# A change to a kernel

A Trainium2 kernel in raw Bass. Each change is traced through the code before it is run; then its result is given, and at the end why.

## The inputs

From the reference program:

~~~python
D_MODEL = 1024
BATCH = 1
SEQ = 512
DEPTH = 2
HEAD_DIM = 64
N_DIFF = 4
DIFF_V = 2 * HEAD_DIM
N_FOX = 8
N_SB = 8
N_BRANCH = 3
D_FF = 2816
Q_BLOCK = 128
EPS = 1e-6
SUBLN_EPS = 1e-5
A_QK = N_DIFF * 2 * HEAD_DIM
W_A = N_DIFF * DIFF_V
W_B = N_FOX * HEAD_DIM
W_C = N_SB * HEAD_DIM
IN_SIZES = (A_QK, A_QK, W_A, W_B, W_B, W_B, N_FOX, W_C, W_C, W_C, N_BRANCH * D_MODEL)
N_IN = 9 * 512 + N_FOX + N_BRANCH * D_MODEL
kernel_name = "hybrid_diff_fox_stickbreak_macaron"
_drawn_inputs = setup_inputs
def setup_inputs(seed: int = 0) -> dict:
    key = jax.random.key(seed)
    ks = jax.random.split(key, 24)
    f32 = jnp.float32
    def nrm(k, shape, fan_in):
        return jax.random.normal(k, shape, f32) * fan_in ** -0.5
    def gain(k, shape):
        return 1.0 + 0.05 * jax.random.normal(k, shape, f32)
    return {
        "x": jax.random.normal(ks[0], (BATCH, SEQ, D_MODEL), f32),
        "ffn1_norm": gain(ks[1], (DEPTH, D_MODEL)),
        "ffn1_w1": nrm(ks[2], (DEPTH, D_MODEL, D_FF), D_MODEL),
        "ffn1_w3": nrm(ks[3], (DEPTH, D_MODEL, D_FF), D_MODEL),
        "ffn1_w2": nrm(ks[4], (DEPTH, D_FF, D_MODEL), D_FF),
        "mix_norm": gain(ks[5], (DEPTH, D_MODEL)),
        "w_in": nrm(ks[6], (DEPTH, D_MODEL, N_IN), D_MODEL),
        "forget_bias": jax.random.uniform(ks[7], (DEPTH, N_FOX), f32, 1.0, 4.0),
        "diff_lq1": 0.1 * jax.random.normal(ks[8], (DEPTH, HEAD_DIM), f32),
        "diff_lk1": 0.1 * jax.random.normal(ks[9], (DEPTH, HEAD_DIM), f32),
        "diff_lq2": 0.1 * jax.random.normal(ks[10], (DEPTH, HEAD_DIM), f32),
        "diff_lk2": 0.1 * jax.random.normal(ks[11], (DEPTH, HEAD_DIM), f32),
        "diff_subln": gain(ks[12], (DEPTH, DIFF_V)),
        "proj_a": nrm(ks[13], (DEPTH, W_A, D_MODEL), W_A),
        "proj_b": nrm(ks[14], (DEPTH, W_B, D_MODEL), W_B),
        "proj_c": nrm(ks[15], (DEPTH, W_C, D_MODEL), W_C),
        "w_out": nrm(ks[16], (DEPTH, D_MODEL, D_MODEL), D_MODEL),
        "ffn2_norm": gain(ks[17], (DEPTH, D_MODEL)),
        "ffn2_w1": nrm(ks[18], (DEPTH, D_MODEL, D_FF), D_MODEL),
        "ffn2_w3": nrm(ks[19], (DEPTH, D_MODEL, D_FF), D_MODEL),
        "ffn2_w2": nrm(ks[20], (DEPTH, D_FF, D_MODEL), D_FF),
        "final_norm": gain(ks[21], (D_MODEL,)),
    }
def setup_inputs(seed=0):
    import zlib
    import numpy as np
    out = dict(_drawn_inputs(seed))
    spreads = {}
    factors = {'diff_lq1': 3.531, 'diff_lk2': 3.203}
    for name, (base, spread) in spreads.items():
        noise = np.random.default_rng([zlib.crc32(name.encode()), seed]).standard_normal(out[name].shape)
        drawn = base * np.exp(spread * noise) if base else spread * noise
        out[name] = __import__('jax').numpy.asarray(drawn.astype(out[name].dtype))
    for name, factor in factors.items():
        out[name] = (out[name] * factor).astype(out[name].dtype)
    return out
~~~

## The kernel

This version passes the check below. Parts that the changes do not touch are left out, as marked.

~~~python
from contextlib import ExitStack, contextmanager
import math
import numpy as np
import concourse.bass as bass
from concourse import mybir
F32 = mybir.dt.float32
F32R = mybir.dt.float32r
BF16 = mybir.dt.bfloat16
F16 = mybir.dt.float16
ACT = mybir.ActivationFunctionType
ALU = mybir.AluOpType
AX_X = mybir.AxisListType.X
P = 128
D_MODEL, SEQ, DEPTH, D_FF = 1024, 512, 2, 2816
# ... lines 15 to 17 left out
ND = D_MODEL // P
NF = D_FF // P
NQ = SEQ // P
NT = 4
# ... lines 22 to 24 left out
UNIT = 8
SLOTS = 3
QK_TILES = 18
# ... lines 28 to 32 left out
LAYER_UNITS = 2 * (FFN_A_UNITS + W2_UNITS * ND) + HEAD_UNITS * NT + TAIL_UNITS * ND // 2 + OUT_UNITS
N_UNITS = DEPTH * LAYER_UNITS
assert LAYER_UNITS % SLOTS == 0 and FFN_A_UNITS % SLOTS == 0 and OUT_UNITS % SLOTS == 0
Q_OFF = [P * i * (i + 1) // 2 for i in range(NQ)]
K_OFF = [P * (j * NQ - j * (j - 1) // 2) for j in range(NQ)]
TRI = P * NQ * (NQ + 1) // 2
PT_OFF = K_OFF[:-1] + [K_OFF[-1] + P]
PT_SIZE = TRI + P
# ... lines 41 to 43 left out
GAINS = 3 * DEPTH + 1
P_GAIN = 0
P_SUBLN = P_GAIN + GAINS * ND
P_FB = P_SUBLN + DEPTH
P_WF = P_FB + DEPTH
P_END = P_WF + DEPTH * ND * N_FOX
# ... lines 50 to 59 left out
class Counts:
# ... lines 61 to 67 left out
    def value(self, sem, ahead=0):
# ... lines 69 to 71 left out
    def skip(self, sem, n=1):
        self.more[sem] += n
    def next(self, sem, n=1):
        self.more[sem] += n
        return self.value(sem)
    def peek(self, sem, n=1):
# ... lines 78 to 88 left out
    def turns(self, first, last):
        self.fold()
        with self.eng.Fori(first, last) as i:
            self.read()
            yield i
            self.fold()
        self.read()
def trunk(nc, x, stream, params, lambdas, const, const_r, const_b, out):
    ctx = ExitStack()
    with ctx:
        def sb(name, cols, dt=F32):
            return ctx.enter_context(nc.sbuf_tensor(name, [P, cols], dt))
        O_HI, O_LO = 0, 3 * NT * SEQ
        QK = 2 * O_LO
        PT_HI = QK + QK_TILES * SEQ
        PT_LO = PT_HI + PT_SIZE
        AREA = PT_LO + PT_SIZE
# ... lines 106 to 114 left out
        area = sb("area", AREA, F32R)
# ... lines 116 to 129 left out
        def g_hi(f):
            return area[:, f * 2 * SEQ:f * 2 * SEQ + SEQ]
        def g_lo(f):
            return area[:, f * 2 * SEQ + SEQ:(f + 1) * 2 * SEQ]
        def half(hd):
            return slice(hd * HEAD, (hd + 1) * HEAD)
        def qk_tile(n):
            return area[:, QK + n * SEQ:QK + (n + 1) * SEQ]
# ... lines 138 to 141 left out
        def q_rest(branch, hd):
            return qk_tile(16 + hd if branch == 2 else branch * 8 + 4 + hd)
        def k_bias(branch, hd):
            return qk_tile(branch * 8 + 6 + hd)
        run_rounded = q_rest(0, 0)
        def val(branch, part):
            at = V_AT[branch] + part * (V_AT[branch + 1] - V_AT[branch]) // 2
            return v_area[:, at:at + (V_AT[branch + 1] - V_AT[branch]) // 2]
        def val_block(branch, head, part, j):
            at = j * P if branch == 0 else j * 3 * HEAD + head * HEAD
            return val(branch, part)[:, at:at + P]
        def tile(k):
            return scratch[:, k * SEQ:(k + 1) * SEQ]
        def first_square(d):
            return (tile(4), tile(6), bias_l[:], rstd[:])[d % 4]
        prob = [scratch[:, 2 * SEQ:2 * SEQ + TRI], scratch[:, 2 * SEQ + TRI:2 * SEQ + 2 * TRI]]
        acc = tile(7)
        ps = ctx.enter_context(nc.psum_tensor("ps", [P, 8, SEQ], F32))
        AUX, OB, SB0 = 2, 3, 4
        def slot(w, k, b=0):
            return w[:, (k * UNIT + b) * P:(k * UNIT + b + 1) * P]
        def stick_bank(j):
            spare = P if j == NQ - 1 else 0
            return ps[:, SB0 + j, spare:spare + (NQ - j) * P]
        def sem(name):
            return ctx.enter_context(nc.semaphore(name))
        x_landed = [sem(f"x_landed{k}") for k in range(2)]
        small_landed = sem("small_landed")
        const_set = sem("const_set")
        landed = [sem(f"landed{k}") for k in range(SLOTS)]
        w_hi_set = sem("w_hi_set")
        w_set = sem("w_set")
        unit_done = sem("unit_done")
# ... lines 175 to 180 stand in the diff
        u_hi_set = sem("u_hi_set")
        u_set = sem("u_set")
        ms_set = sem("ms_set")
        rstd_set = sem("rstd_set")
        gate_in = sem("gate_in")
        gate_out = sem("gate_out")
        up_set = sem("up_set")
        hid_set = sem("hid_set")
        g_hi_set = sem("g_hi_set")
        g_set = sem("g_set")
        lam_in = sem("lam_in")
        lam_out = sem("lam_out")
        wf_hi_set = sem("wf_hi_set")
        wf_set = sem("wf_set")
        forget_mm = sem("forget_mm")
        forget_in = sem("forget_in")
        forget_out = sem("forget_out")
        staged = sem("staged")
        qk_hi_set = sem("qk_hi_set")
        qk_set = sem("qk_set")
        turned = sem("turned")
# ... lines 202 to 222 left out
        tail_read = sem("tail_read")
        m_mid = sem("m_mid")
        m_hi_set = sem("m_hi_set")
        m_set = sem("m_set")
# ... lines 227 to 230 left out
        def _(sp):
            half = ND * SEQ // 2
            sp.dma_start(par[:], params).then_inc(x_landed[0], 16)
            sp.dma_start(cst[:], const).then_inc(x_landed[0], 16)
            sp.dma_start(h[:, 0:half], x[:, 0:half]).then_inc(x_landed[0], 16)
            counts = Counts(sp, [w_set])
            def load(unit, k):
                sp.dma_start(w_raw[:, k * UNIT * P:(k + 1) * UNIT * P], stream[unit, :, :]).then_inc(landed[k], 16)
            load(0, 0)
            sp.dma_start(h[:, half:], x[:, half:]).then_inc(x_landed[1], 16)
            load(1, 1)
            load(2, 2)
            sp.dma_start(scratch[:, 0:ROUNDED * P], const_r).then_inc(small_landed, 16)
            sp.dma_start(scratch[:, 1024:1024 + 2 * SEQ], const_b).then_inc(small_landed, 16)
            sp.dma_start(scratch[:, 5 * SEQ:6 * SEQ], lambdas).then_inc(small_landed, 16)
            with counts.turns(0, N_UNITS // SLOTS) as i:
                for k in range(SLOTS):
                    sp.wait_ge(w_set, counts.next(w_set))
                    sp.dma_start(w_raw[:, k * UNIT * P:(k + 1) * UNIT * P],
                                 stream[bass.ds(i * SLOTS + SLOTS + k, 1), :, :].rearrange("a p n -> p (a n)")
                                 ).then_inc(landed[k], 16)
            for d in range(ND):
                sp.wait_ge(y_set, d + 1)
                sp.dma_start(out[:, d * SEQ:(d + 1) * SEQ], tile(d)).then_inc(stored, 16)
            sp.wait_ge(stored, 16 * ND)
            for k in range(SLOTS):
                sp.wait_ge(landed[k], 16 * (N_UNITS // SLOTS + 1))
# ... lines 258 to 268 stand in the diff
                return pe.matmul(dst, lo, x_hi, start=False, stop=stop, **kw)
            def u(k):
                return u_hi[:, k * SEQ:(k + 1) * SEQ], u_lo[:, k * SEQ:(k + 1) * SEQ]
            def u_unit(bank, k, part=(0, UNIT), first=False):
                if part[0] == 0:
                    pe.wait_ge(w_set, c.next(w_set))
                for b in range(*part):
                    if first:
                        pe.wait_ge(u_set, c.next(u_set))
                    last = three(ps[:, bank, :], slot(w_hi, k, b), slot(w_lo, k, b), *u(b),
                                 start=b == 0, stop=b == UNIT - 1)
                return last
            def sum_of_squares():
                pe.wait_ge(acc_set, c.next(acc_set, ND))
                pe.matmul(ps[:, 7, :], ones, acc, start=True, stop=True).then_inc(ms_set, 1)
            def ffn():
                pe.wait_ge(up_set, c.next(up_set))
                u_unit(0, 0, first=True).then_inc(unit_done, 1)
                sum_of_squares()
                u_unit(1, 1).then_inc(unit_done, 2)
                c.skip(w_set)
                with c.turns(0, NF // 3) as _i:
# ... lines 291 to 296 left out
                with c.turns(0, ND // 2) as _i:
                    for d in range(2):
                        pe.wait_ge(h_set, c.next(h_set))
                        for k in range(W2_UNITS):
                            pe.wait_ge(w_set, c.next(w_set))
                            for b in range(min(UNIT, NF - k * UNIT)):
# ... lines 303 to 307 left out
                                last = three(ps[:, 6 + d, :], slot(w_hi, k, b), slot(w_lo, k, b),
                                             g_hi(f), g_lo(f), start=f == 0, stop=f == NF - 1)
                            last.then_inc(unit_done, 1)
                c.skip(g_set, NF)
            def forget():
                pe.wait_ge(const_set, 2)
                pe.wait_ge(wf_set, c.next(wf_set))
                for k in range(ND):
                    at = PT_HI + k * P
                    last = three(ps[:, AUX, :], area[:, at:at + P], area[:, at + ND * P:at + ND * P + P], *u(k),
                                 start=k == 0, stop=k == ND - 1)
                last.then_inc(forget_mm, 1)
                pe.wait_ge(rstd_set, c.next(rstd_set))
            def scores(branch, hd):
                for i in range(NQ):
                    pe.matmul(ps[:, SB0 + i, i * P:(i + 1) * P], ident_b, causal_b, start=True, stop=True)
                for i in range(NQ):
# ... lines 325 to 328 left out
                    pe.matmul(dst, q_rest(branch, hd)[:, m], k_bias(branch, hd)[:, 0:n], start=False, stop=True,
                              skip_group_check=True).then_inc(score_set, 1)
            def turn_probs(buf):
                for i in range(NQ):
                    pe.wait_ge(prob_set, c.next(prob_set))
                    for j in range(i + 1):
                        at = Q_OFF[i] + j * P
                        last = pe.transpose(ps[:, SB0 + j, (i - j) * P:(i - j + 1) * P], prob[buf][:, at:at + P], ident)
                last.then_inc(probs_turned, 1)
            def turn_values(st):
                for j in range(NQ):
                    last = pe.transpose(ps[:, AUX, j * P:(j + 1) * P], tile(st)[:, j * P:(j + 1) * P], ident)
                last.then_inc(turned, 1)
            def wide_keys(j):
                n = max(WIDE, (NQ - j) * P)
                end = PT_OFF[j] + (NQ - j) * P
                return n, area[:, PT_HI + end - n:PT_HI + end], area[:, PT_LO + end - n:PT_LO + end]
            def weighted(branch, head, first, final):
# ... lines 347 to 349 left out
                for j in range(NQ):
# ... lines 351 to 353 left out
                    last = three(ps[:, OB, SEQ - n:SEQ], v_hi, v_lo, w_hi_j, w_lo_j,
                                 start=first and j == 0, stop=final and j == NQ - 1)
                if final:
                    last.then_inc(o_mm, 1)
            def stick_scores(hd):
# ... lines 359 to 361 left out
                for j in range(NQ):
# ... lines 363 to 366 left out
                    pe.matmul(dst, k[:, m], q_rest(2, hd)[:, SEQ - n:], start=False, stop=True,
                              skip_group_check=True).then_inc(score_set, 1)
            def stick_sums():
                for i in range(NQ):
                    pe.wait_ge(pt_set, c.next(pt_set))
                    n, *parts = wide_keys(i)
                    for j in range(i + 1):
                        width = max(WIDE, (NQ - j) * P)
                        for part in parts:
                            last = pe.matmul(ps[:, SB0 + j, width - n:width], negtri_r if i == j else negones_r,
                                             part, start=False, stop=i == NQ - 1, skip_group_check=True)
                        if i == NQ - 1:
                            last.then_inc(stick_set, 1)
            def diff_norm(bank=AUX):
                pe.wait_ge(o_sq, c.next(o_sq))
                pe.matmul(ps[:, bank, :], ones, tile(7), start=True, stop=True).then_inc(o_ms, 1)
            def unit(k, first_block=0, end=UNIT, first=False):
                last = u_unit(k % 2, k % SLOTS, (first_block, end), first)
                if end == UNIT:
                    last.then_inc(unit_done, 1)
            def rest_of_tile(unit):
# ... lines 388 to 396 stand in the diff
                pe.wait_ge(qk_set, c.next(qk_set, 2))
                scores(0, 0)
                unit(1, 2, 7)
                pe.wait_ge(exp_set, c.next(exp_set, NQ))
                scores(0, 1)
                c.skip(exp_set, NQ)
                unit(1, 7)
            def heads(before):
                if before:
                    rest_of_tile(unit)
                    pe.wait_ge(staged, c.next(staged))
                    unit(2)
                    turn_probs(0)
                else:
                    unit(0, first=True)
                    sum_of_squares()
                    forget()
                    unit(1)
                    pe.wait_ge(staged, c.next(staged))
                    unit(2)
                pe.wait_ge(staged, c.next(staged))
                unit(3, 0, 3)
                if before:
                    weighted(0, 0, True, True)
                unit(3, 3, 5)
# ... lines 422 to 427 stand in the diff
                unit(4, 0, 6)
                if before:
                    pe.wait_ge(o_rstd, c.next(o_rstd))
                turn_values(0)
                stick_sums()
                unit(4, 6)
                pe.wait_ge(staged, c.next(staged))
                unit(5, 0, 3)
                weighted(2, 0, True, False)
                stick_scores(1)
                unit(5, 3)
                pe.wait_ge(staged, c.next(staged))
                unit(6, 0, 7)
                stick_sums()
                unit(6, 7)
                pe.wait_ge(staged, c.next(staged))
                unit(7, 0, 4)
                weighted(2, 1, False, True)
                pe.wait_ge(rows_set, c.next(rows_set))
                pe.wait_ge(qk_set, c.next(qk_set, 2))
                scores(1, 0)
                turn_values(1)
                unit(7, 4)
                pe.wait_ge(staged, c.next(staged))
                unit(8, 0, 2)
                turn_probs(0)
                unit(8, 2)
                weighted(1, 0, True, False)
                pe.wait_ge(rows_set, c.next(rows_set))
                scores(1, 1)
# ... lines 458 to 464 stand in the diff
                    if end == UNIT:
                        last.then_inc(unit_done, 1)
                rest_of_tile(gate)
                pe.wait_ge(v_set, c.peek(v_set))
                gate(2, 0, 5)
                turn_probs(0)
                gate(2, 5, 7)
                weighted(0, 0, True, True)
                gate(2, 7)
                diff_norm(SB0)
                c.skip(o_rstd)
                tail()
            def branch_products(k0, b0, banks, waits):
                for n, branch in enumerate(TAIL_ORDER):
                    if branch == 0:
                        pe.wait_ge(o_set, c.peek(o_set))
                    pe.wait_ge(tail_read, c.peek(tail_read, waits[n]))
                    for k in range(NT):
                        b = b0 + n * NT + k
                        s, b = (k0 + b // UNIT) % SLOTS, b % UNIT
                        if b == 0:
                            pe.wait_ge(w_set, c.next(w_set))
                        at = (branch * NT + k) * SEQ
                        last = three(ps[:, banks[n], :], slot(w_hi, s, b), slot(w_lo, s, b),
                                     area[:, O_HI + at:O_HI + at + SEQ], area[:, O_LO + at:O_LO + at + SEQ],
                                     start=k == 0, stop=k == NT - 1)
                        if b == UNIT - 1 or k == NT - 1:
                            last.then_inc(unit_done if b == UNIT - 1 else proj_mm, 1)
            def tail():
# ... lines 494 to 496 left out
                def gates(before):
                    for k in range(3):
                        pe.wait_ge(tail_read, c.peek(tail_read, before + k))
                        u_unit(k, k).then_inc(unit_done, 1)
                with c.turns(0, ND // 2 - 1) as _i:
# ... lines 502 to 504 left out
                    c.skip(tail_read, 12)
                products()
                gates(10)
                c.skip(tail_read, 12)
                def out_blocks(d, blocks):
                    for b in blocks:
                        if d == 0:
                            pe.wait_ge(m_set, c.next(m_set))
                        last = three(ps[:, 6 + d % 2, :], slot(w_hi, d % SLOTS, b), slot(w_lo, d % SLOTS, b),
                                     area[:, M_HI + b * SEQ:M_HI + (b + 1) * SEQ],
                                     area[:, M_LO + b * SEQ:M_LO + (b + 1) * SEQ], start=b == 0, stop=b == UNIT - 1)
                    return last
                for d in range(2):
                    pe.wait_ge(h_set, c.next(h_set))
                    pe.wait_ge(tail_read, c.peek(tail_read, (2, 7)[d]))
# ... lines 520 to 527 left out
                c.skip(w_set)
            with c.turns(0, DEPTH) as _l:
# ... lines 530 to 536 left out
        wf_bank = area[:, PT_HI:PT_HI + 2 * ND * P]
# ... lines 538 to 546 left out
        def keys(part, j):
            return area[:, part + PT_OFF[j]:part + PT_OFF[j] + (NQ - j) * P]
# ... lines 549 to 554 left out
        def half_val(branch, hd, part):
            at = 2 * hd * HEAD
            return val(branch, part).rearrange("p (j e) -> p j e", j=NQ)[:, :, at:at + HEAD]
        @block.scalar
        def _(act):
            c = Counts(act, [*landed, unit_done, act_done, h_set, ms_set, gate_in, hid_set, forget_in,
                             staged, turned, score_set, max_set, probs_turned, sp_set, stick_set, o_mm, o_ms,
                             o_norm, tail_read, m_mid])
            def hi(dst, src):
                return act.activation(dst, src, ACT.Copy)
            def split(k, after=True):
# ... lines 566 to 568 left out
                hi(w_hi[:, k * UNIT * P:(k + 1) * UNIT * P], w_raw[:, k * UNIT * P:(k + 1) * UNIT * P]
# ... lines 570 to 584 left out
            def hidden(at, k0, k1):
# ... lines 586 to 590 left out
                hi(area[:, bass.ds(at, SEQ)], tile(3)).then_inc(g_hi_set, 1)
            def ffn(gain):
# ... lines 593 to 595 left out
                split(2)
                with c.turns(0, NF // 3) as i:
                    for f in range(3):
                        hidden(i * (6 * SEQ) + (f + 1) * (2 * SEQ), 2 * f % SLOTS, (2 * f + 1) % SLOTS)
                with c.turns(0, ND // 2) as i:
                    for d in range(2):
                        for k in range(W2_UNITS):
                            split(k)
                        follow((i * 2 + d) * SEQ, gain + (i * 2 + d))
            def forget(layer):
                for k in range(ND):
                    dst = wf_bank[:, k * P:(k + 1) * P].rearrange("p (r n) -> p r n", n=N_FOX)
                    last = hi(dst, wf_source(layer, k))
                last.then_inc(wf_hi_set, 1)
                norm()
                split_qk(2, 0, 0)
                act.wait_ge(forget_in, c.next(forget_in))
                act.activation(tile(2), tile(3), ACT.Abs).then_inc(act_done, 1)
                act.wait_ge(act_done, c.next(act_done))
                act.activation(tile(2), tile(2), ACT.Exp, scale=-1.0).then_inc(act_done, 1)
                act.wait_ge(act_done, c.next(act_done))
# ... lines 617 to 622 stand in the diff
            def qk_hi(branch, which, k):
                act.wait_ge(staged, c.next(staged))
                for hd in range(2):
                    src = tile(k % 2)[half(hd), :]
                    if which == 0:
                        hi(q_twice(branch, hd)[half(1 - hd), :], src)
                        last = hi(q_twice(branch, hd)[half(hd), :], src)
                    else:
                        last = hi(k_both(branch, hd)[half(hd), :], src)
                        if branch != 2:
                            last = hi(k_bias(branch, hd)[half(hd), :], src)
                last.then_inc(qk_hi_set, 1)
            def exps(buf):
                for i in range(NQ):
                    act.wait_ge(max_set, c.next(max_set))
                    act.activation(query_block(buf, i), ps[:, SB0 + i, 0:(i + 1) * P], ACT.Exp,
                                   bias=neg_max(buf, i), accum_out=total(buf, i)).then_inc(exp_set, 1)
            def turned_hi():
                act.wait_ge(probs_turned, c.next(probs_turned))
                for j in range(NQ):
                    hi(keys(PT_HI, j), ps[:, SB0 + j, 0:(NQ - j) * P]).then_inc(pt_hi_set, 1)
# ... lines 644 to 656 left out
            def softplus_hi():
                for j in range(NQ):
                    act.wait_ge(sp_set, c.next(sp_set))
                    hi(keys(PT_HI, j), key_block(1, j)).then_inc(pt_hi_set, 1)
            def stick_weights():
# ... lines 662 to 664 left out
                for j in range(NQ):
                    act.wait_ge(act_done, c.next(act_done))
                    hi(keys(PT_HI, j), key_block(0, j)).then_inc(pt_hi_set, 1)
            def values_hi(branch):
                act.wait_ge(turned, c.next(turned))
                if branch == 0:
                    hi(val(0, 0), ps[:, AUX, :]).then_inc(v_hi_set, 1)
                else:
                    for hd in range(2):
                        hi(half_val(branch, hd, 0), half_tile(hd)).then_inc(v_hi_set, 1)
            def output_hi(branch, t):
                at = (t + branch * NT) * SEQ + O_HI
                if branch == 0:
                    act.wait_ge(o_norm, c.next(o_norm))
                    hi(area[:, bass.ds(at, SEQ)], tile(7)).then_inc(o_hi_set, 1)
                else:
                    act.wait_ge(o_mm, c.next(o_mm))
                    hi(area[:, bass.ds(at, SEQ)], ps[:, OB, :]).then_inc(o_hi_set, 1)
# ... lines 683 to 686 left out
                act.wait_ge(o_ms, c.next(o_ms))
                act.activation(tile(7), ps[:, bank, :], ACT.Ln, bias=cst[:, C_EPS + 1:C_EPS + 2],
                               scale=1.0 / (2 * HEAD)).then_inc(act_done, 1)
                act.wait_ge(act_done, c.next(act_done))
                act.activation(tile(7), tile(7), ACT.Exp, scale=-0.5).then_inc(o_rstd, 1)
            def rest_of_tile(t, project):
                values_hi(0)
                turned_hi()
                split(0)
                c.skip(score_set, NQ)
                exps(0)
                output_hi(1, t - 1)
                c.skip(score_set, NQ)
                exps(1)
                split(1)
                if project:
                    qk_hi(2, 0, 0)
                turned_hi()
            def heads(t, before):
                if before:
                    rest_of_tile(t, project=True)
# ... lines 708 to 713 stand in the diff
                split(2)
                if before:
                    output_rstd()
                stick_logs()
                softplus_hi()
                if before:
                    output_hi(0, t - 1)
                split(0)
                values_hi(2)
                stick_weights()
                split(1)
                qk_hi(1, 0, 3)
                stick_logs()
                softplus_hi()
                qk_hi(1, 2, 4)
                c.skip(staged)
                split(2)
                stick_weights()
                split(0)
                c.skip(score_set, NQ)
                exps(0)
                output_hi(2, t)
                values_hi(1)
                split(1)
                turned_hi()
                qk_hi(0, 0, 6)
                qk_hi(0, 2, 7)
                c.skip(staged)
                split(2)
                c.skip(score_set, NQ)
                exps(1)
# ... lines 745 to 751 stand in the diff
                split(2)
                output_rstd(SB0)
                output_hi(0, NT - 1)
                def gates(splits=True):
                    for k in range(3):
                        if splits:
                            split(k)
                        act.wait_ge(tail_read, c.next(tail_read))
                        act.activation(tile(1 + k), tile(6 * (k % 2)), ACT.Sigmoid).then_inc(gate_out, 1)
                def mixed_hi(at):
                    c.skip(tail_read, 3)
                    act.wait_ge(m_mid, c.next(m_mid))
                    hi(area[:, bass.ds(at, SEQ)], tile(4)).then_inc(m_hi_set, 1)
                def pair(at):
                    split(0)
                    mixed_hi(at + M_HI)
                    split(1)
                    split(2)
                    gates()
                    mixed_hi(at + (M_HI + SEQ))
                act.preload_act_table(ACT.Sigmoid)
                gates(splits=False)
                with c.turns(0, ND // 2 - 1) as i:
# ... lines 775 to 781 left out
            c.skip(h_set, 2)
            c.skip(tail_read, 9)
# ... lines 784 to 795 left out
            hi(cst_b[:], scratch[:, 0:IN_BF16 * P])
            hi(cst_r[:], scratch[:, IN_BF16 * P:ROUNDED * P]).then_inc(const_set, 1)
# ... lines 798 to 800 left out
            with c.turns(0, DEPTH) as layer:
# ... lines 802 to 806 left out
        def _(dve):
            c = Counts(dve, [w_hi_set, unit_done, vec_done, h_set, sq_set, acc_set, u_hi_set, rstd_set, gate_out,
                             gate_in, up_set, g_hi_set, wf_hi_set, forget_mm, forget_in, forget_out, qk_hi_set,
                             v_hi_set, score_set, exp_set, log_set, pt_hi_set, o_rstd, o_norm, o_hi_set,
                             proj_mm, tail_read, m_mid, m_hi_set, prob_set, qk_set])
# ... lines 812 to 817 left out
            def u_part(at, gain):
                dve.wait_ge(u_hi_set, c.next(u_hi_set))
                dve.scalar_tensor_tensor(u_lo[:, bass.ds(at, SEQ)], h[:, bass.ds(at, SEQ)], times(gain),
                                         u_hi[:, bass.ds(at, SEQ)].bitcast(F32), ALU.mult, ALU.subtract
                                         ).then_inc(u_set, 1)
            def add_square(square):
                dve.wait_ge(sq_set, c.next(sq_set))
                dve.tensor_tensor(acc, acc, square, ALU.add).then_inc(acc_set, 1)
                dve.wait_ge(acc_set, c.next(acc_set))
            def update(at, bank, factor, gain):
                dve.scalar_tensor_tensor(h[:, bass.ds(at, SEQ)], ps[:, bank, :], factor,
                                         h[:, bass.ds(at, SEQ)], ALU.mult, ALU.add).then_inc(h_set, 1)
# ... lines 830 to 832 left out
            def hidden(at, pair, k0, k1):
                a, b, e, v = tile(0), tile(1), tile(2), tile(3)
                dve.wait_ge(unit_done, c.next(unit_done))
                dve.tensor_tensor(a, ps[:, 2 * pair, :], rstd[:], ALU.mult).then_inc(gate_in, 1)
                c.skip(gate_in)
                split(k0)
                dve.wait_ge(unit_done, c.next(unit_done))
                dve.tensor_tensor(b, ps[:, 2 * pair + 1, :], rstd[:], ALU.mult).then_inc(up_set, 1)
                dve.wait_ge(up_set, c.next(up_set))
                dve.wait_ge(gate_out, c.next(gate_out))
                dve.tensor_tensor(v, e, b, ALU.mult).then_inc(hid_set, 1)
                split(k1)
                dve.wait_ge(g_hi_set, c.next(g_hi_set))
                lo(area[:, bass.ds(at + SEQ, SEQ)], v, area[:, bass.ds(at, SEQ)]).then_inc(g_set, 1)
            def ffn(gain):
# ... lines 848 to 851 left out
                with c.turns(0, NF // 3) as i:
                    for f in range(3):
                        hidden(i * (6 * SEQ) + (f + 1) * (2 * SEQ), (f + 1) % 3, 2 * f % SLOTS, (2 * f + 1) % SLOTS)
                dve.memset(acc, 0.0).then_inc(vec_done, 1)
                dve.wait_ge(vec_done, c.next(vec_done))
                with c.turns(0, ND // 2) as i:
                    for d in range(2):
                        for k in range(W2_UNITS - 1):
                            dve.wait_ge(unit_done, c.next(unit_done))
                            split(k)
                        dve.wait_ge(unit_done, c.next(unit_done))
                        update((i * 2 + d) * SEQ, 6 + d, 0.5, gain + (i * 2 + d))
                        split(2)
            def forget(layer):
                dve.wait_ge(wf_hi_set, c.next(wf_hi_set))
                for k in range(ND):
                    dst, hi_part = (wf_bank[:, (n + k) * P:(n + k + 1) * P].rearrange("p (r n) -> p r n", n=N_FOX)
                                    for n in (ND, 0))
                    last = lo(dst, wf_source(layer, k), hi_part)
                last.then_inc(wf_set, 1)
                dve.wait_ge(rstd_set, c.next(rstd_set))
# ... lines 873 to 883 stand in the diff
                dve.wait_ge(forget_in, c.next(forget_in))
                dve.tensor_scalar(neg, y, -1.0, 0.0, ALU.mult, ALU.max).then_inc(vec_done, 1)
                dve.wait_ge(vec_done, c.next(vec_done))
                dve.wait_ge(forget_out, c.next(forget_out))
                dve.tensor_tensor_scan(run, soft, neg, 0.0, ALU.add, ALU.add).then_inc(forget_in, 1)
                dve.wait_ge(forget_in, c.next(forget_in))
                dve.wait_ge(forget_out, c.next(forget_out))
                run_hi = run_rounded.bitcast(F32)
                lo(soft, run, run_rounded).then_inc(vec_done, 1)
                dve.wait_ge(vec_done, c.next(vec_done))
                def mask(k):
                    return cst[:, C_MASK + k:C_MASK + k + 1]
                dve.scalar_tensor_tensor(bias_l[:], run_hi, mask(0), base_l[:], ALU.mult, ALU.add).then_inc(vec_done, 1)
                dve.wait_ge(vec_done, c.next(vec_done))
                dve.scalar_tensor_tensor(bias_l[:], soft, mask(1), bias_l[:], ALU.mult, ALU.add).then_inc(vec_done, 1)
                dve.wait_ge(vec_done, c.next(vec_done))
# ... lines 900 to 912 stand in the diff
            def take(k, scale):
                if k >= 2:
                    dve.wait_ge(qk_set, c.peek(qk_set, 0))
                dve.wait_ge(unit_done, c.next(unit_done))
                dve.scalar_tensor_tensor(tile(k % 2), ps[:, k % 2, :], scale, rstd[:], ALU.mult, ALU.mult
                                         ).then_inc(staged, 1)
            def stage_qk(branch, which, k):
                stage(k, SCALE if which == 0 else 1.0)
                qk_lo(branch, which, k)
            def qk_lo(branch, which, k):
                dve.wait_ge(qk_hi_set, c.next(qk_hi_set))
                for hd in range(2):
                    src = tile(k % 2)[half(hd), :]
                    if which == 0:
                        last = lo(q_rest(branch, hd)[half(hd), :], src, q_twice(branch, hd)[half(hd), :])
                    else:
                        last = lo(k_both(branch, hd)[half(1 - hd), :], src, k_both(branch, hd)[half(hd), :])
                last.then_inc(qk_set, 1)
                c.skip(qk_set)
            def rows(head, branch, hd):
                o = half(1 - hd)
                dve.tensor_scalar(q_rest(branch, hd)[o, :], bias_l[o, :], cst[o, bass.ds(head + C_SEL, 1)], None,
                                  ALU.mult).then_inc(rows_set, 1)
            def block_max(buf, i):
# ... lines 937 to 940 left out
                dve.tensor_scalar(neg_max(buf, i), top, -1.0, None, ALU.mult).then_inc(max_set, 1)
            def softmax(buf, done):
                for i in range(NQ + 1):
                    if i < NQ:
                        block_max(buf, i)
                    if i > 0:
# ... lines 947 to 950 left out
                        dve.tensor_scalar(q, q, inverse(buf, i - 1), None, ALU.mult).then_inc(done, 1)
                        c.skip(done)
            def difference(layer):
                dve.wait_ge(vec_done, c.peek(vec_done, 0))
                for i in range(NQ + 1):
                    if i < NQ:
                        block_max(1, i)
                    if i > 0:
# ... lines 959 to 961 left out
                        dve.tensor_scalar(inverse(1, i - 1), inverse(1, i - 1), lam[:, bass.ds(layer, 1)],
                                          None, ALU.mult).then_inc(vec_done, 1)
                        dve.wait_ge(vec_done, c.next(vec_done))
                        dve.scalar_tensor_tensor(query_block(0, i - 1), query_block(1, i - 1), inverse(1, i - 1),
                                                 query_block(0, i - 1), ALU.mult, ALU.add).then_inc(prob_set, 1)
            def turned_lo():
                for j in range(NQ):
                    dve.wait_ge(pt_hi_set, c.next(pt_hi_set))
                    lo(keys(PT_LO, j), ps[:, SB0 + j, 0:(NQ - j) * P], keys(PT_HI, j)).then_inc(pt_set, 1)
            def stick_softplus():
                c.skip(score_set, NQ)
                for j in range(NQ):
                    dve.wait_ge(log_set, c.next(log_set))
                    k = key_block(1, j)
                    dve.scalar_tensor_tensor(k, stick_bank(j), 0.0, k, ALU.max, ALU.add).then_inc(sp_set, 1)
                for j in range(NQ):
                    dve.wait_ge(pt_hi_set, c.next(pt_hi_set))
                    lo(keys(PT_LO, j), key_block(1, j), keys(PT_HI, j)).then_inc(pt_set, 1)
            def stick_lo():
                for j in range(NQ):
                    dve.wait_ge(pt_hi_set, c.next(pt_hi_set))
                    lo(keys(PT_LO, j), key_block(0, j), keys(PT_HI, j)).then_inc(pt_set, 1)
            def values_lo(branch):
# ... lines 985 to 987 left out
                else:
                    dve.wait_ge(v_hi_set, c.next(v_hi_set, 2))
                    for hd in range(2):
                        last = lo(half_val(branch, hd, 1), half_tile(hd), half_val(branch, hd, 0))
                    last.then_inc(v_set, 1)
            def output_lo(branch, t, layer):
                at = (t + branch * NT) * SEQ
                src = ps[:, OB, :]
                if branch == 0:
                    dve.wait_ge(o_rstd, c.next(o_rstd))
                    dve.scalar_tensor_tensor(tile(7), ps[:, OB, :], lam[:, bass.ds(layer + 2, 1)], tile(7),
                                             ALU.mult, ALU.mult).then_inc(o_norm, 1)
# ... lines 1000 to 1002 left out
                lo(area[:, bass.ds(at + O_LO, SEQ)], src, area[:, bass.ds(at + O_HI, SEQ)]).then_inc(o_set, 1)
# ... lines 1004 to 1021 left out
            def heads(t, layer, before):
                if before:
# ... lines 1024 to 1030 left out
                if before:
# ... lines 1032 to 1056 left out
            def gates(splits=True):
                for k in range(3):
# ... lines 1059 to 1062 left out
                    dve.tensor_tensor(tile(6 * (k % 2)), ps[:, k, :], rstd[:], ALU.mult).then_inc(tail_read, 1)
                    c.skip(tail_read)
                    if splits:
                        split(k)
                dve.wait_ge(gate_out, c.next(gate_out, 3))
            def mix(banks, at, inside):
                m, part = tile(4), tile(5)
                for b in range(3):
                    if b in inside:
                        dve.wait_ge(proj_mm, c.next(proj_mm))
                    elif inside == (0, 2):
                        dve.wait_ge(unit_done, c.next(unit_done))
                    dve.tensor_tensor(part if b else m, tile(1 + b), ps[:, banks[b], :], ALU.mult
                                      ).then_inc(tail_read, 1)
                    dve.wait_ge(tail_read, c.next(tail_read))
                    if b:
                        done = m_mid if b == 2 else vec_done
                        dve.tensor_tensor(m, m, part, ALU.add).then_inc(done, 1)
                        dve.wait_ge(done, c.next(done))
                    if b == 1 and inside == (0, 2):
                        split(0)
                dve.wait_ge(m_hi_set, c.next(m_hi_set))
                lo(area[:, bass.ds(at + M_LO, SEQ)], m, area[:, bass.ds(at + M_HI, SEQ)]).then_inc(m_set, 1)
# ... lines 1086 to 1092 stand in the diff
                output_lo(0, NT - 1, layer)
                def pair(at):
                    mix((5, 6, 3), at, (0, 2))
                    used(1)
                    used(2)
                    gates()
                    mix((7, 4, 5), at + SEQ, (1,))
                gates(splits=False)
                with c.turns(0, ND // 2 - 1) as i:
                    pair(i * (2 * SEQ))
                    gates()
                pair((ND - 2) * SEQ)
                dve.memset(acc, 0.0).then_inc(vec_done, 1)
                dve.wait_ge(vec_done, c.next(vec_done))
                for d in range(ND):
                    dve.wait_ge(unit_done, c.next(unit_done))
                    update(d * SEQ, 6 + d % 2, 1.0, gain + d)
                    split(d % SLOTS)
                dve.wait_ge(unit_done, c.next(unit_done))
                split(2)
            dve.sem_inc(up_set, 3)
            dve.sem_inc(h_set, 2)
            dve.sem_inc(o_set, 1)
            dve.sem_inc(tail_read, 9)
            c.skip(up_set, 3)
            c.skip(h_set, 2)
            c.skip(tail_read, 9)
# ... lines 1120 to 1131 left out
            n = DEPTH * 2
            pairs = tile(4)[:, 0:n * HEAD]
            dve.tensor_tensor(pairs, SQ[:, 0:n * HEAD], SQ[:, n * HEAD:2 * n * HEAD], ALU.mult).then_inc(vec_done, 1)
# ... lines 1135 to 1137 left out
            for layer in range(DEPTH):
# ... lines 1139 to 1141 left out
                dve.tensor_scalar(lam[:, layer:layer + 1], lam[:, layer:layer + 1], -lam_init(layer), None,
                                  ALU.add).then_inc(vec_done, 1)
                dve.wait_ge(vec_done, c.next(vec_done))
                dve.tensor_scalar(lam[:, 2 + layer:3 + layer], par[:, P_SUBLN + layer:P_SUBLN + layer + 1],
                                  1.0 - lam_init(layer), None, ALU.mult).then_inc(vec_done, 1)
# ... lines 1147 to 1149 left out
            with c.turns(0, DEPTH) as layer:
# ... lines 1151 to 1154 left out
            for d in range(ND):
                g = P_GAIN + 3 * DEPTH * ND + d
                dve.scalar_tensor_tensor(tile(d), h[:, d * SEQ:(d + 1) * SEQ], par[:, g:g + 1], rstd[:],
                                         ALU.mult, ALU.mult).then_inc(y_set, 1)
def constants():
    k, q = np.arange(P)[:, None], np.arange(P)[None, :]
    c = np.zeros((P, C_END), np.float32)
# ... lines 1162 to 1169 left out
    for g, sign in enumerate((-1, -1, 1, 1)):
        c[:, C_MASK + g] = sign * (group == g)
    c[:, C_EPS], c[:, C_EPS + 1] = EPS, SUBLN_EPS
    r = np.zeros((P, ROUNDED * P), np.float32)
# ... lines 1174 to 1181 left out
    b = np.zeros((P, 2 * SEQ), np.float32)
# ... lines 1183 to 1188 left out
def weight_stream(a):
    empty = np.zeros((1, P, UNIT, P), np.float32)
    branch = {"a": 0, "b": 3 * 512, "c": 9 * 512 + N_FOX - 3 * 512}
    gate0 = 9 * 512 + N_FOX
    def columns(w, at, n=1):
        return w[:, at:at + n * P].reshape(ND, P, n, P).transpose(2, 1, 0, 3)
    def ffn(w1, w3, w2):
        both = np.stack([columns(w1, 0, NF), columns(w3, 0, NF)], 1).reshape(2 * NF, P, UNIT, P)
        down = w2.reshape(NF, P, ND, P).transpose(2, 1, 0, 3)
        down = np.concatenate([down, np.zeros((ND, P, W2_UNITS * UNIT - NF, P), np.float32)], 2)
        down = down.reshape(ND, P, W2_UNITS, UNIT, P).transpose(0, 2, 1, 3, 4).reshape(-1, P, UNIT, P)
        both = [both[:2], empty, both[2:]]
        return both + [down]
    parts = []
    for n in range(DEPTH):
        parts += ffn(a["ffn1_w1"][n], a["ffn1_w3"][n], a["ffn1_w2"][n])
        w_in = a["w_in"][n]
        for t in range(NT):
# ... lines 1207 to 1209 left out
        proj = np.concatenate([a[f"proj_{'abc'[b]}"][n].reshape(NT, P, ND, P) for b in TAIL_ORDER], 0)
# ... lines 1211 to 1218 left out
def small_params(a):
    p = np.zeros((P, P_END), np.float32)
    gains = []
    for n in range(DEPTH):
# ... lines 1223 to 1230 left out
def lambda_rows(a):
    rows = [a[f"diff_l{x}{m}"][n] for x in "qk" for n in range(DEPTH) for m in (1, 2)]
# ... lines 1233 to 1251 left out
~~~

## The check

Each version is built for the chip and then run in the instruction-level simulator with its race detector on. The run must end, and the outputs must be finite and agree with the reference within bounds. A version can fail by a data race, a semaphore race, a deadlock, NaN or inf, wrong values, a read of memory that it has not written, or a refusal by the build. The simulator fills memory that was never written with NaN and refuses most reads of bytes that still belong to an earlier tile. The race detector takes semaphore waits and drains, with what follows from them, as order. Queue order serves between TensorE's matmuls and transposes, except in the row-tile case below; on another engine it does not order a compute instruction's write after an earlier compute instruction's read, whatever the distance. It also counts as data races, when nothing orders them, two engines on one PSUM bank and 32-partition quadrant, reads included; two matmuls from different row tiles of one tiling mode into one bank and quadrant; and two Pool instructions in which different Q7 cores both read or both write the same 16 partitions, the cores being counted from each operand's start partition. A wait on an engine's compute instruction covers its earlier compute instructions. Most reads of SBUF or PSUM bytes last written under another tensor's name are refused, padding included.

## Change 1, to the kernel above

~~~diff
--- before.py
+++ after.py
@@ -175,6 +175,7 @@
         vec_done = sem("vec_done")
         act_done = sem("act_done")
         zeros_set = sem("zeros_set")
+        pads_set = sem("pads_set")
         h_set = sem("h_set")
         sq_set = sem("sq_set")
         acc_set = sem("acc_set")
@@ -258,11 +259,19 @@
         @block.gpsimd
         def _(pool):
             pool.memset(v_area[:].bitcast(F32), 0.0).then_inc(zeros_set, 1)
+            for layer in range(DEPTH):
+                pool.wait_ge(forget_mm, layer + 1)
+                for hd in range(2):
+                    pool.memset(q_rest(2, hd)[half(1 - hd), :].bitcast(F32), 0.0)
+                for part in (PT_HI, PT_LO):
+                    zeros = area[:, part + PT_OFF[-1] - P:part + PT_OFF[-1]]
+                    last = pool.memset(zeros.bitcast(F32), 0.0)
+                last.then_inc(pads_set, 1)
         @block.tensor
         def _(pe):
             c = Counts(pe, [w_set, u_set, acc_set, rstd_set, up_set, g_set, h_set, wf_set, staged,
                             rows_set, qk_set, v_set, exp_set, prob_set, pt_set, o_sq, o_rstd, o_set,
-                            tail_read, m_set])
+                            tail_read, m_set, pads_set])
             def three(dst, hi, lo, x_hi, x_lo, start, stop, **kw):
                 pe.matmul(dst, hi, x_hi, start=start, stop=False, **kw)
                 pe.matmul(dst, hi, x_lo, start=False, stop=False, **kw)
@@ -388,9 +397,8 @@
                 pe.wait_ge(staged, c.next(staged, 2))
                 unit(0, 0, 3)
                 turn_values(0)
-                unit(0, 3, 7)
+                unit(0, 3)
                 turn_probs(1)
-                unit(0, 7)
                 unit(1, 0, 2)
                 weighted(1, 1, False, True)
                 pe.wait_ge(rows_set, c.next(rows_set, 2))
@@ -422,6 +430,8 @@
                 if before:
                     diff_norm()
                 pe.wait_ge(qk_set, c.next(qk_set, 2))
+                if not before:
+                    pe.wait_ge(pads_set, c.next(pads_set))
                 stick_scores(0)
                 unit(3, 5)
                 pe.wait_ge(staged, c.next(staged))
@@ -458,7 +468,7 @@
                 c.skip(exp_set, 2 * NQ)
             def mixer():
                 heads(False)
-                with c.turns(1, NT) as _t:
+                for _t in range(1, NT):
                     heads(True)
                 def gate(k, first_block=0, end=UNIT):
                     last = u_unit(k, k, (first_block, end))
@@ -617,6 +627,11 @@
                 act.activation(tile(2), tile(2), ACT.Ln, bias=1.0).then_inc(forget_out, 1)
                 act.wait_ge(forget_in, c.next(forget_in))
                 hi(run_rounded, tile(4)).then_inc(forget_out, 1)
+            def key_bias():
+                act.wait_ge(forget_in, c.next(forget_in))
+                for branch in (1, 0):
+                    for hd in range(2):
+                        hi(k_bias(branch, hd)[half(1 - hd), :], tile(6)[half(1 - hd), :])
             def split_qk(branch, which, k):
                 split(k % SLOTS)
                 qk_hi(branch, which, k)
@@ -708,6 +723,7 @@
                     qk_hi(2, 2, 1)
                 else:
                     split_qk(2, 2, 1)
+                    key_bias()
                 c.skip(staged)
                 if before:
                     output_square()
@@ -745,7 +761,7 @@
             def mixer(layer, gain):
                 forget(layer)
                 heads(0, False)
-                with c.turns(1, NT) as t:
+                for t in range(1, NT):
                     heads(t, True)
                 rest_of_tile(NT, project=False)
                 output_square()
@@ -873,11 +889,6 @@
                 stage_qk(2, 0, 0)
                 y, soft, neg, run = tile(3), tile(2), tile(6), tile(4)
                 dve.wait_ge(forget_mm, c.next(forget_mm))
-                for part in (PT_HI, PT_LO):
-                    zeros = area[:, part + PT_OFF[-1] - P:part + PT_OFF[-1]]
-                    dve.memset(zeros.bitcast(F32), 0.0)
-                for hd in range(2):
-                    dve.memset(q_rest(2, hd)[half(1 - hd), :].bitcast(F32), 0.0)
                 dve.tensor_tensor(y, ps[:, AUX, :], rstd[:], ALU.mult).then_inc(vec_done, 1)
                 dve.wait_ge(vec_done, c.next(vec_done))
                 dve.tensor_scalar(y, y, par[:, bass.ds(layer + P_FB, 1)], None, ALU.add).then_inc(forget_in, 1)
@@ -900,13 +911,8 @@
                 stage(1, 1.0)
                 dve.scalar_tensor_tensor(neg, run_hi, mask(2), base_r[:], ALU.mult, ALU.add).then_inc(vec_done, 1)
                 dve.wait_ge(vec_done, c.next(vec_done))
-                for branch in (1, 0):
-                    for hd in range(2):
-                        o = half(1 - hd)
-                        last = dve.scalar_tensor_tensor(k_bias(branch, hd)[o, :], soft[o, :], mask(3)[o, :],
-                                                        neg[o, :], ALU.mult, ALU.add)
-                last.then_inc(vec_done, 1)
-                dve.wait_ge(vec_done, c.next(vec_done))
+                dve.scalar_tensor_tensor(neg, soft, mask(3), neg, ALU.mult, ALU.add).then_inc(forget_in, 1)
+                c.skip(forget_in)
             def stage(k, scale):
                 take(k, scale)
                 split(k % SLOTS)
@@ -1086,7 +1092,7 @@
             def mixer(layer, gain):
                 forget(layer)
                 heads(0, layer, False)
-                with c.turns(1, NT) as t:
+                for t in range(1, NT):
                     heads(t, layer, True)
                 rest_of_tile(NT, layer, project=False)
                 used(2)
~~~

### Trace

1. Hunks in order.
- H1: new semaphore `pads_set`.
- H2: Pool gains a loop: wait `forget_mm >= layer+1`, memset half of `q_rest(2,hd)`, memset two P-wide pads in PT_HI and PT_LO, `pads_set += 1` on the last.
- H3: `pads_set` joins PE's `Counts`.
- H4: PE `rest_of_tile`: `unit(0,3,7)`, `turn_probs(1)`, `unit(0,7)` becomes `unit(0,3)`, `turn_probs(1)`; banks 0 and 4..7, `unit_done`, `prob_set`.
- H5: PE waits `pads_set` before the first `stick_scores(0)`.
- H6, H9, H12: `turns(1, NT)` becomes a Python loop on PE, ACT and DVE.
- H7, H8: ACT `key_bias()` waits `forget_in`, copies `tile(6)` halves into `k_bias`; called after `split_qk(2,2,1)` in the first `heads`.
- H10: the four DVE memsets are removed.
- H11: DVE writes `neg` (`tile(6)`) in place, increments `forget_in`; four `k_bias` writes and one `vec_done` increment and wait are removed.

2. H2 addresses. K_OFF = [0, 512, 896, 1152], PT_OFF = [0, 512, 896, 1280], TRI = 1280, PT_SIZE = 1408. The pads are PT_HI+[1152,1280) and PT_LO+[1152,1280) = PT_HI+[2560,2688). `wf_bank` is PT_HI+[0,2048). Does the first pad overwrite forget weights still in use? PE's `forget` reads `area[:, at + ND*P ...]`, which for k=1 is exactly PT_HI+[1152,1280). `last.then_inc(forget_mm, 1)` sits on the last matmul, the Trainium skill (TensorE: Matmul & The Clock Gate) states that matmuls complete in program order, and Pool waits `forget_mm`. DVE's earlier write there is covered by `pe.wait_ge(wf_set, ...)`. Closed.

3. H2 against other earlier users. `q_rest(2,hd)` is `qk_tile(16+hd)`; QK = 12288, so tiles 16 and 17 are columns 20480..21504. `g_lo(21)` ends at 22528, so these columns and part of the PT area were FFN g buffers. Their readers are PE matmuls before `forget` and DVE's `lo`, which reads `g_hi` as it writes `g_lo`; that `lo` and the writers are covered by PE's `g_set` waits. In layer 1 the earlier stick-score reads are also PE instructions. The `forget_mm` wait covers PE's earlier instructions, so these are ordered.

4. H2 against concurrent users. DVE `stage_qk(2,0,0)` writes `q_rest(2,hd)[half(hd)]`; Pool writes `half(1-hd)`, so the partitions are disjoint. `keys(part,2)` ends at 1152 and `keys(part,3)` starts at 1280, leaving the pads untouched. The readers are `stick_scores` (`q_rest(2,hd)[:, SEQ-n:]`) and `wide_keys(3)`, both on PE after the `pads_set` wait. Counts: Pool adds 1 per layer and PE takes 1 per layer, values 1 then 2. The second increment needs `forget_mm >= 2`, which PE issues after its first wait. The next layer's `wf_bank` write follows the whole tail and FFN chain. No semaphore fault here.

5. Pool neighbours. The check counts as a race two Pool instructions in which different Q7 cores write the same 16 partitions, with cores counted from each operand's start partition. The Trainium skill (GPSIMD Engine Reference) warns that consecutive Pool instructions are no barrier between cores. The new writes in layer 0:
- hd=0: `half(1)`, partitions 64..127, start 64. Counted core 0 writes 64..79, core 3 writes 112..127.
- hd=1: `half(0)`, partitions 0..63, start 0, cores 0..3.
- pads: partitions 0..127, start 0. Core 4 writes 64..79, core 7 writes 112..127.
So partitions 64..79 are written by core 0 in the first memset and by core 4 in the third and fourth.

6. Is there an ordering between those instructions? The only wait is `pool.wait_ge(forget_mm, layer + 1)` ahead of all four. The only increment is on `last`, and Pool never waits on it. The opening `v_area` memset also writes 64..79 with core 4; its `zeros_set` waiter is in lines left out, so no claim rests on it. Within the loop no printed line separates the hd=0 memset from the pad memsets. The bytes differ, but the rule as stated is about the 16 partitions, not bytes. This pair meets the rule on every schedule, as soon as `forget_mm` reaches 1.

7. Operand legality in H2. All operands are SBUF, written as F32 views, with start partitions 0 or 64. No PSUM is touched by Pool. The tensor name stays `area`, so later reads see bytes under the right name.

8. H7, H11 counts. DVE increments `forget_in` after y, after the scan, and now after the last `neg` write: 3 per layer. DVE consumes `next`, `next`, `skip`; ACT consumes two in `forget` and one in `key_bias`. Other increments of the count cancel against nothing, and the totals agree. Could the third increment meet ACT's second wait? DVE waits `forget_out` from `hi(run_rounded, ...)` before it, and that copy follows ACT's second wait. Closed.

9. Deadlock at `key_bias`? ACT runs `split(1)`, then `qk_hi(2,2,1)` waiting `staged`. DVE's `stage(1, 1.0)` supplies it through `take`, and its `split` needs only ACT's earlier `split(1)`. DVE then reaches the increment with no further ACT dependency, so the wait is met.

10. `key_bias` data. It reads `tile(6)` after the `forget_in` wait. `k_bias(0,hd)` is tile 6+hd and `k_bias(1,hd)` is tile 14+hd; `run_rounded` is tile 4, a different tile. The copies carry no increment. PE reads `k_bias` after `qk_set`, which follows `qk_hi_set` from later ACT instructions, and a wait covers earlier ones. Does DVE overwrite `tile(6)` early? `prob[1]` spans scratch columns 2304..3584 and includes `tile(6)` (3072..3584). The lines writing `key_block(1, j)` are left out; the printed DVE writes to it wait `log_set`, an ACT increment after `key_bias`. Values: the same expression, rounded once to F32R by the copy, over partitions the old code used half by half.

11. H10, H11 removed waits. The memsets carried none. The removed `vec_done` pair ordered DVE's `k_bias` writes, which no longer exist. The in-place `neg` op follows a `vec_done` wait on its producer.

12. H4. `unit_done` for unit 0 now fires before `turn_probs(1)`. PE needs nothing new, since `w_set` is taken at block 0. DVE can read bank 0 while PE writes banks 4..7, which are different banks. `turn_probs(1)` only moves later on PE.

13. H6, H9, H12. All three engines unroll t = 1, 2, 3 together, and `Counts` keeps static offsets inside the layer loop. `bass.ds` receives integers or layer expressions. The body of `Counts.value` is left out. SBUF use is unchanged.

14. Weighing. Counts, deadlock, names and values close in steps 2 to 4 and 7 to 13. The open fault is steps 5 and 6: a Pool memset starting at partition 64, followed with no wait by memsets starting at partition 0 that write the same partitions. It arises in the first mixer of layer 0. The doubt is whether the detector needs overlapping bytes; then `pads_set` would close the riskiest accesses and the version would pass. By the rule as worded, the forecast is a data race.

Verdict before the run: it fails with a data race (chance of passing: 35 in 100).

### Result

The version failed with a data race.

~~~text
RaceCondition: Serialization hazard (Pool instruction with Q7 core 0 writing SBUF partitions 64-79 then Pool instruction with Q7 core 4 writing SBUF partitions 64-79): the earlier instruction is Pool instruction #6 and engine Pool is only synchronized with Pool instructions through #5 when the current instruction issues; two Q7 cores both reading, or both writing, the same 16 SBUF partitions at the same time can corrupt data and hang the Pool engine (seen on trn2 hardware). Make the Pool engine wait for the earlier instruction's completion before it issues the current one.
Earlier instruction:
I-131 :  PL Memset wait:S[forget_mm]>=1 out=[dt.float32@area_set+1576960:[[24320, 64], [1, 512]]] mode=Const constant=0 
Current instruction:
I-133 :  PL Memset out=[dt.float32@area_set+22656:[[24320, 128], [1, 128]]] mode=Const constant=0 
~~~

## Trying a fix

Steps 5 and 6 of the trace found this: I-131, Pool instruction #6, is the hd=0 memset from partition 64, and I-133 is the PT_HI pad from partition 0, so cores 0 and 4 both write partitions 64-79. Pool needs a wait on the half memsets before the pads; reordering would leave the same pair.

~~~diff
--- before.py
+++ after.py
@@ -177,4 +177,5 @@
         zeros_set = sem("zeros_set")
         pads_set = sem("pads_set")
+        halves_set = sem("halves_set")
         h_set = sem("h_set")
         sq_set = sem("sq_set")
@@ -263,5 +264,6 @@
                 pool.wait_ge(forget_mm, layer + 1)
                 for hd in range(2):
-                    pool.memset(q_rest(2, hd)[half(1 - hd), :].bitcast(F32), 0.0)
+                    pool.memset(q_rest(2, hd)[half(1 - hd), :].bitcast(F32), 0.0).then_inc(halves_set, 1)
+                pool.wait_ge(halves_set, 2 * layer + 2)
                 for part in (PT_HI, PT_LO):
                     zeros = area[:, part + PT_OFF[-1] - P:part + PT_OFF[-1]]
~~~

Both half memsets finish before either pad starts, which separates cores 0 and 4. The halves use the same cores only on disjoint partitions, and both pads start at 0. `halves_set` reaches 2, then 4; layer 1 starts after PE's `pads_set` wait. The added semaphore is small. The main risk is hidden: `key_bias` reads `tile(6)` without an increment, and ACT's left-out `stick_logs` likely writes `key_block(1, j)`, which overlaps it, so a read-then-write race may show. Chance of passing: 62 in 100.

The patched version passed the check.

The pass confirms that a completion wait between the half memsets and the pads cures the fault; the patched version was not run on a chip. The pads also wait for the hd=1 memset, which starts at partition 0 as they do and needed no wait. The forecast's `stick_logs` risk was a guess at left-out lines; no such race was reported.

## Why change 1 failed

The check's stated rule decides the case: two Pool instructions race when, with nothing that orders them, different Q7 cores write the same 16 partitions, with the cores counted from each operand's start partition. Before the change these memsets ran on DVE, where the rule does not apply. The message says that such a pair can corrupt data and hang the Pool engine, as seen on trn2 hardware, and the Trainium skill (GPSIMD Engine Reference) agrees that consecutive Pool instructions are no barrier between cores.

The trace in hindsight. Steps 5 and 6 decided it, and they hold. The result settles the doubt of step 14: the detector needs no overlapping bytes. The patched version adds only `halves_set` and one Pool wait, and its pass supports, in the simulator, the closures of steps 8 to 13. Step 10 rested on left-out lines for the writers of `key_block(1, j)`, and did not ask what orders ACT's own later writes there after its read of `tile(6)`. Step 13 rested on the body of `Counts.value`, and step 3 in part on the left-out `g_set` waits. The trace named no second fault, and none showed.

To carry over. When instructions move onto Pool, count the Q7 cores from each operand's start partition. Where two instructions both read or both write the same 16 partitions with different cores, even at disjoint bytes, look for a wait, direct or through other engines, or an explicit drain, that puts the first one's completion before the second issues.
